# A change to a kernel

A Trainium2 kernel in raw Bass. Each change is traced through the code before it is run; then its result is given, and at the end why.

## The inputs

From the reference program:

~~~python
D_MODEL = 1024
BATCH = 1
SEQ = 512
DEPTH = 2
N_META = 16
N_MIXERS = 3
CHUNK = 64
LEAD_PAD = (-N_META) % CHUNK
RMS_EPS = 1e-6
D_FF = 4 * D_MODEL
GDN_QK_HEADS = 8
GDN_V_HEADS = 16
GDN_HEAD_DIM = 128
GDN_CONV = 4
GDN_QK_DIM = GDN_QK_HEADS * GDN_HEAD_DIM
GDN_V_DIM = GDN_V_HEADS * GDN_HEAD_DIM
GDN_CONV_DIM = 2 * GDN_QK_DIM + GDN_V_DIM
GDN_IN = GDN_CONV_DIM + GDN_V_DIM + 2 * GDN_V_HEADS
MLSTM_HEADS = 8
MLSTM_QK_DIM = D_MODEL // 2
MLSTM_V_DIM = D_MODEL
MLSTM_DQK = MLSTM_QK_DIM // MLSTM_HEADS
MLSTM_DV = MLSTM_V_DIM // MLSTM_HEADS
MLSTM_IN = 2 * MLSTM_QK_DIM + 2 * MLSTM_V_DIM + 2 * MLSTM_HEADS
GATE_SOFTCAP = 15.0
MLA_HEADS = 16
MLA_NOPE = 64
MLA_ROPE = 32
MLA_QK = MLA_NOPE + MLA_ROPE
MLA_V = 64
MLA_Q_RANK = 384
MLA_KV_RANK = 256
MLA_IN = MLA_Q_RANK + MLA_KV_RANK + MLA_ROPE
ROPE_THETA = 10000.0
Q_BLOCK = 128
N_GDN_LAYERS = len(range(0, DEPTH, N_MIXERS))
N_MLSTM_LAYERS = len(range(1, DEPTH, N_MIXERS))
DEPTH_2 = 1
CTX_LEN = 256
def setup_inputs(seed=0):
    out = dict(first_inputs(seed))
    for name, value in second_inputs(seed + 1).items():
        if name != "x":
            out[name + "_2"] = value
    return out
def setup_inputs(seed=0):
    import zlib
    import numpy as np
    out = dict(_drawn_inputs(seed))
    spreads = {}
    factors = {'gdn_norm': 3.801,
     'mlstm_norm': 8.0,
     'ctx_2': 5.472,
     'c_ctx_2': 8.0,
     'b_mod_2': 3.922,
     'norm1_g_2': 8.0,
     'norm2_g_2': 22.69,
     'ret_log_rate_2': 32.576,
     'ret_gn_g_2': 25.42,
     'q_norm_g_2': 8.0,
     'k_norm_g_2': 8.0,
     'final_norm_g_2': 7.536}
    for name, (base, spread) in spreads.items():
        noise = np.random.default_rng([zlib.crc32(name.encode()), seed]).standard_normal(out[name].shape)
        drawn = base * np.exp(spread * noise) if base else spread * noise
        out[name] = jnp.asarray(drawn.astype(out[name].dtype))
    for name, factor in factors.items():
        out[name] = (out[name] * factor).astype(out[name].dtype)
    return out
~~~

## The kernel

This version passes the check below. Parts that the changes do not touch are left out, as marked.

~~~python
from contextlib import ExitStack
import numpy as np
import concourse.bass as bass
from concourse import mybir
F32 = mybir.dt.float32
F32R = mybir.dt.float32r
U32 = mybir.dt.uint32
ALU = mybir.AluOpType
ACT = mybir.ActivationFunctionType
P = 128
D = 1024
KT = D // P
N_META, SEQ, CTX = 16, 512, 256
# ... lines 14 to 30 left out
RH = 4
AH, AKV, AHD = 8, 2, 64
KEYS = SEQ + CTX
# ... lines 34 to 70 left out
SB_CONST = SB_H + KT * T * 4
CONST_BYTES = 5376
SB_XA = SB_CONST + CONST_BYTES
X_BYTES = KT * T * 4
SB_XB = SB_XA + 2 * X_BYTES
SB_G = SB_XB + 2 * X_BYTES
SB_END = 229368
# ... lines 78 to 93 left out
def build_program(nc, A, out):
    with ExitStack() as ctx:
        sems = {}
        def S(name):
            if name not in sems:
                sems[name] = ctx.enter_context(nc.semaphore(name))
            return sems[name]
        def at(name, shape, offset, dt=F32):
            assert offset + int(np.prod(shape[1:])) * 4 <= SB_END, (name, offset)
            return nc.alloc_sbuf_tensor_at(name, shape, dt, offset=offset)
        class Region:
            def __init__(self, start, end):
                self.next, self.end = start, end
            def take(self, name, shape, dt=F32):
                t = at(name, shape, self.next, dt)
                self.next += -(-int(np.prod(shape[1:])) * 4 // 32) * 32
                assert self.next <= self.end, (name, self.next - self.end)
                return t
# ... lines 112 to 127 left out
        xb_hi = at("xb_hi", [P, KT, T], SB_XB, F32R)
        xb_lo = at("xb_lo", [P, KT, T], SB_XB + X_BYTES, F32R)
        ps = ctx.enter_context(nc.psum_tensor("ps", [P, 8, 512], F32))
# ... lines 131 to 135 left out
        def head_roots(name, offset):
            return at(name + "_root", [P, T], offset), at(name + "_hi", [P, T], offset + T * 4, F32R), at(name + "_lo", [P, T], offset, F32R)
# ... lines 138 to 207 left out
        LATE = [(0, N_META, SEQ)]
# ... lines 209 to 221 left out
        def flat(x, pieces):
            a = pieces[0][1]
            return x[:, a:a + pieces[0][2] * len(pieces)]
# ... lines 225 to 332 left out
        def dve_norm_rows(dve, turn, pieces, scale=1):
# ... lines 334 to 511 left out
        def dve_two_layers(dve, base, first, groups, pieces, scale=None, beside=None, rows=None, scaled=None, biased=False):
# ... lines 513 to 554 left out
        def dve_down(dve, evac, hb, j, pieces, scale=None, split=True, scaled=None):
# ... lines 556 to 575 left out
            pe.sem_inc(S("head_all"), 2)
# ... lines 577 to 758 left out
            dve.tensor_scalar(misc[0:GH, 1:2], misc[0:GH, 0:1], -1.0, None, ALU.mult).then_inc(S("gates_d"), 1)
            dve.tensor_tensor(gt_a[0:GH, :], gt_a[0:GH, :], gt_r2[0:GH, :], ALU.add).then_inc(S("gates_d"), 1)
            dve.wait_ge(S("gates_d"), 2)
            dve.tensor_scalar(gt_g[0:GH, 0:T], gt_a[0:GH, :], misc[0:GH, 1:2], None, ALU.mult).then_inc(S("gates_d"), 1)
# ... lines 763 to 767 left out
            dve.tensor_scalar(g_row[32:32 + GH, 0:T], gt_r2[32:32 + GH, :], -1.0, None, ALU.mult).then_inc(S("gates_d"), 1)
# ... lines 769 to 780 left out
            dve.tensor_copy(g_tok[0:CH, 4, :], ps[0:CH, 6, 0:P]).then_inc(S("gates_d"), 1)
# ... lines 782 to 988 left out
            pe.sem_inc(S("head_all"), 16)
# ... lines 990 to 1008 left out
        def act_gdn(act):
            def half(t):
# ... lines 1011 to 1030 left out
                for l in range(MERGES):
# ... lines 1032 to 1043 left out
                    if l == 0 and t == HALVES - 1:
# ... lines 1045 to 1048 left out
                        act.activation(on_row[0:8, 4 * CH:T], ps[0:8, 5, 0:T - 4 * CH], ACT.Copy).then_inc(S("head_st"), 8)
# ... lines 1050 to 1053 left out
                for x, g in groups_of(t):
                    act.wait_ge(S("g_o"), nth(t, x))
                    act.activation(qkv[:, 16 + 4 * g:20 + 4 * g, chunk_cols(t)], four_of(4 * x + 3, P), ACT.Copy).then_inc(S("g_oev"), 1)
# ... lines 1057 to 1090 left out
        def dve_gdn(dve):
# ... lines 1092 to 1095 left out
            def small_inverses(t):
# ... lines 1097 to 1101 left out
                for n, k in enumerate((2, 1)):
# ... lines 1103 to 1110 left out
                    dve.tensor_tensor(rest[:, :, :, k + 1:4], rest[:, :, :, k + 1:4], product, ALU.add).then_inc(S("g_sb"), 1)
# ... lines 1112 to 1114 left out
            def merge(s, b, wait, step):
                def part(at_):
                    at_ += (BLK + 1) * 2 * s * b
                    return g_X[0:X_ROWS, at_:at_ + BLK * s].rearrange("p (i c) -> p i c", c=BLK)[:, :, 0:s]
# ... lines 1119 to 1127 left out
                else:
                    dve.tensor_reduce(to, product, mybir.AxisListType.X, ALU.add).then_inc(S("g_sb"), 1)
# ... lines 1130 to 1155 left out
            def half(t):
# ... lines 1157 to 1164 left out
                if t == HALVES - 1:
                    dve.wait_ge(S("head_sums"), 16 + 4)
                    for x in range(2):
                        dve.tensor_scalar(head_stat[0:CH, 0:72].rearrange("p (t x q) -> p t x q", x=2, q=4)[:, :, x, :],
                                          ps[0:CH, 4 * x + 1, SQ_AT:SQ_AT + 36].rearrange("p (t q) -> p t q", q=4), 1.0 / P, EPS,
                                          ALU.mult, ALU.add).then_inc(S("g_sb"), 1)
# ... lines 1171 to 1220 left out
        def pool_differences(pool, t):
# ... lines 1222 to 1224 left out
            for x in range(2):
                d = heads4(g_D[t % 2], x)
                pool.tensor_tensor(d, d, g_neg[0:CH, None, :].to_broadcast([CH, 4, CH]), ALU.add).then_inc(S("g_dif"), 1)
# ... lines 1228 to 1368 left out
        def act_gdn_out(act):
# ... lines 1370 to 1374 left out
            for t in range(N_Z, 2 * N_Z):
                if t == N_Z + 4:
                    act.wait_ge(S("head_sums"), 32)
                    act.activation(on_row[0:8, 4 * CH:T], ps[0:8, 6, 0:T - 4 * CH], ACT.Copy).then_inc(S("head_st"), 8)
# ... lines 1379 to 1387 left out
        def dve_gdn_out(dve):
# ... lines 1389 to 1393 left out
            def low(t):
                hi, lo = (xa_hi, xa_lo) if t < KT else (xb_hi, xb_lo)
                dve.wait_ge(S("two_hi"), t + 1)
                dve.scalar_tensor_tensor(lo[:, t % KT, :], qkv[:, 16 + t, 0:T], prm("gdn_norm", 0), hi[:, t % KT, :].bitcast(F32),
                                         ALU.mult, ALU.subtract).then_inc(S("two_lo"), 1)
# ... lines 1399 to 1507 left out
        GDN_A, GDN_D, GDN_P = 8, 12, 1
# ... lines 1509 to 1525 left out
        def act_mls_gates(act):
            act.wait_ge(S("gates_d"), GDN_D + 1)
            act.wait_ge(S("gates_z"), 4)
            for a, x in ((0, c_i), (32, c_f)):
                x = x[a:a + MH, 0:T]
                act.activation(x, x, ACT.Tanh, bias=misc[a:a + MH, 2:3], scale=1.0 / GATE_CAP).then_inc(S("gates_a"), 1)
            f, ln = c_f[32:40, 0:T], c_ln[32:40, 0:T]
            act.wait_ge(S("gates_a"), GDN_A + 2)
            act.activation(ln, f, ACT.Abs, scale=GATE_CAP).then_inc(S("gates_a"), 1)
            act.wait_ge(S("gates_a"), GDN_A + 3)
            act.activation(ln, ln, ACT.Exp, scale=-1.0).then_inc(S("gates_a"), 1)
            act.wait_ge(S("gates_a"), GDN_A + 4)
            act.activation(ln, ln, ACT.Ln, bias=1.0).then_inc(S("gates_a"), 1)
        def act_mls_gates_rows(act):
            act.wait_ge(S("gates_d"), GDN_D + 26)
            act.activation(c_R1[32:40, :], c_t[0:8, :], ACT.Exp).then_inc(S("gates_a"), 1)
            act.activation(c_R1[64:72, :], c_cum[0:8, :], ACT.Exp, scale=-1.0).then_inc(S("gates_a"), 1)
            act.activation(c_R2[32:40, :], c_f[0:8, :], ACT.Exp).then_inc(S("gates_a"), 1)
            act.activation(c_kp[0:8, :], c_kp[0:8, :], ACT.Exp).then_inc(S("gates_a"), 1)
        def dve_mls_gates(dve):
            dve.wait_ge(S("set"), 8 + 7)
            dve.wait_ge(S("gates_a"), GDN_A + 2)
            dve.tensor_scalar(c_i[0:8, 0:T], c_i[0:8, 0:T], GATE_CAP, None, ALU.mult).then_inc(S("gates_d"), 1)
            dve.tensor_scalar(c_mn[32:40, 0:T], c_f[32:40, 0:T], GATE_CAP, 0.0, ALU.mult, ALU.min).then_inc(S("gates_d"), 1)
            dve.wait_ge(S("gates_a"), GDN_A + 5)
            dve.wait_ge(S("gates_d"), GDN_D + 3)
            dve.tensor_tensor(c_mn[32:40, :], c_mn[32:40, :], c_ln[32:40, :], ALU.subtract).then_inc(S("gates_d"), 1)
# ... lines 1553 to 1558 left out
            dve.tensor_tensor(c_i[0:8, :], c_i[0:8, :], c_cum[0:8, :], ALU.subtract).then_inc(S("gates_d"), 1)
# ... lines 1560 to 1570 left out
            dve.tensor_scalar(c_R1[0:8, :], c_M[0:8, :], -1.0, None, ALU.mult).then_inc(S("gates_d"), 1)
            dve.tensor_tensor(by_chunk(c_t[0:8, :]), c_mp[0:8, 0:NCH, None].to_broadcast([8, NCH, CH]), by_chunk(c_M[0:8, :]),
                              ALU.subtract).then_inc(S("gates_d"), 1)
            dve.tensor_tensor(c_cum[0:8, :], c_cum[0:8, :], c_M[0:8, :], ALU.add).then_inc(S("gates_d"), 1)
            dve.tensor_tensor(by_chunk(c_f[0:8, :]), by_chunk(c_i[0:8, :]), top.to_broadcast([8, NCH, CH]), ALU.subtract)\
                .then_inc(S("gates_d"), 1)
            dve.tensor_tensor(c_kp[0:8, :], c_mp[0:8, 0:NCH], top.rearrange("p n t -> p (n t)"), ALU.subtract).then_inc(S("gates_d"), 1)
            dve.tensor_copy(c_R2[0:8, :], c_i[0:8, :]).then_inc(S("gates_d"), 1)
# ... lines 1579 to 1667 left out
        def pe_mls_rows(pe):
# ... lines 1669 to 1675 left out
            for n in range(8):
# ... lines 1677 to 1681 left out
                mm.then_inc(S("head_all"), 1)
        def act_mls(act):
            def values(i):
                act.activation(c_vst[:, :, :], chunk_of(ml[:, 8:16], i), ACT.Copy).then_inc(S("c_vst"), 1)
# ... lines 1686 to 1689 left out
            def chunk(i, last):
                for x in range(2):
                    act.wait_ge(S("c_d0"), i * 4 + 2 * x + 2)
                    act.activation(c_B1[x][0:CH], c_B1[x][0:CH], ACT.Exp).then_inc(S("c_e"), 1)
                if i:
                    squares(i - 1)
                for x in range(2):
                    act.wait_ge(S("v_turned"), GDN_HALVES + i * 2 + x + 1)
                    act.activation(c_VA[x][0:CH, :, 0:P], four(4 * x, P, CH), ACT.Copy).then_inc(S("v_copied"), 1)
# ... lines 1699 to 1710 left out
        def dve_mls(dve):
# ... lines 1712 to 1716 left out
            for i in range(NCH):
                for x in range(2):
                    n = i * 2 + x + 1
                    dve.wait_ge(S("c_nm"), n)
                    dve.tensor_tensor(c_B1[x][0:CH], four(4 * x, CH, CH), tok(i, 0, x, CH), ALU.add).then_inc(S("c_d0"), 1)
# ... lines 1722 to 1791 left out
        def act_mls_out(act):
# ... lines 1793 to 1799 left out
            for t in range(8):
                act.wait_ge(S("gated_y"), t + 1)
                act.activation(flat(xb_hi[:, t], LATE), flat(mh_y[:, t % 2], LATE), ACT.Copy, scale=prm("mls_norm", t)).then_inc(S("gated_hi"), 1)
            act_mod(act)
            act_down(act, HalfBlock(HB_MLS_OUT), 3, LATE, ("out_ev", 2), scaled=lambda k: prm("ffn_norm1", k))
        def dve_mls_out(dve):
# ... lines 1806 to 1816 left out
            dve.tensor_tensor(lo, root_, hi.bitcast(F32), ALU.subtract).then_inc(S("head_lo"), 1)
            dve.wait_ge(S("c_og"), NCH)
            def gated(t):
                dve.wait_ge(S("head_all"), 32 + 2 + t + 1)
                if t >= 2:
                    dve.wait_ge(S("gated_lo"), t - 1)
                dve.tensor_tensor(flat(mh_y[:, t % 2], LATE), ml[:, 8 + t, N_META:T], ps[:, 4 + t % 4, 0:SEQ], ALU.mult).then_inc(S("gated_y"), 1)
            def low(t):
                dve.wait_ge(S("gated_hi"), t + 1)
                dve.scalar_tensor_tensor(flat(xb_lo[:, t], LATE), flat(mh_y[:, t % 2], LATE), prm("mls_norm", t), flat(xb_hi[:, t], LATE).bitcast(F32),
                                         ALU.mult, ALU.subtract).then_inc(S("gated_lo"), 1)
# ... lines 1828 to 1832 left out
            for j in range(4):
                dve_down(dve, "out_ev", HalfBlock(HB_MLS_OUT + j), j, LATE, scaled=(3, lambda k: prm("ffn_norm1", k)))
        def pe_mls_out(pe):
            for j in range(4):
                pe_hb(pe, HalfBlock(HB_MLS_OUT + j), xb_hi, xb_lo, LATE, "out_ev", 2 * j, per_k=("gated_lo", 0) if j == 0 else None)
        TOK = [(0, 0, SEQ)]
        CTXP = [(0, 0, CTX)]
        b2_r = Region(SB_G, SB_END)
        b_rope = b2_r.take("b_rope", [P, 4, SEQ])
        b2_r = Region(SB_G + 4 * 2 * T * 2, SB_END)
        b_q = b2_r.take("b_q", [P, RH, SEQ])
        b_kv = b2_r.take("b_kv", [P, RH, 2 * KEYS])
        B_G_AT = b2_r.next
        b_g = b2_r.take("b_g", [P, RH, SEQ])
        b_qk = b2_r.take("b_qk", [P, 6, SEQ])
        b_av = b2_r.take("b_av", [P, KEYS])
        b_ctx_at = b2_r.next
        b_ctx = b2_r.take("b_ctx", [P, KT, CTX])
        b_mod = b2_r.take("b_mod", [P, MOD_GROUPS, 12])
        b_modc = b2_r.take("b_modc", [P, MOD_GROUPS, 4])
        mod_r = b2_r.take("mod_r", [P, 16])
        b_gain = b2_r.take("b_gain", [P, 3, KT])
        bc_r = Region(b_ctx_at, b_ctx_at + KT * CTX * 4)
        b_pos = bc_r.take("b_pos", [P, 2, SEQ])
        b_lpos = bc_r.take("b_lpos", [P, 2, 2])
        b_dec = bc_r.take("b_dec", [P, 2, RH, 2])
        b_lg = bc_r.take("b_lg", [P, 2 * RH])
        b_e, b_s, b_big = (bc_r.take("b_" + n, [P, 2 * RH]) for n in ("e", "s", "big"))
# ... lines 1861 to 1864 left out
        mod_x = at("mod_x", [P, 2, D], SB_G)
        assert md_r.next <= b_ctx_at
        ctx_sq = at("ctx_sq", [P, KT, CTX], SB_G + (KT + 6) * T * 4)
        bc_hi = at("bc_hi", [P, KT, CTX], SB_XB, F32R)
        bc_lo = at("bc_lo", [P, KT, CTX], SB_XB + KT * CTX * 4, F32R)
        bt_r = Region(SB_XB + 2 * KT * CTX * 4, SB_G)
        b_tau = bt_r.take("b_tau", [P, 2, SEQ + 3 * P])
        b_perm = bt_r.take("b_perm", [P, 2, P])
# ... lines 1873 to 1883 stand in the diff
        rr_r = Region(B_G_AT - (RH - 1) * 2 * KEYS * 4, B_G_AT)
        hn_roots = head_roots("hn", rr_r.next)
        rr_r.next += 2 * T * 4
        hn_sq = rr_r.take("hn_sq", [P, 6, T])
        hn_st = [rr_r.take(f"hn_st{c}", [P, P], F32R) for c in range(2)]
        ret_y = at("ret_y", [P, SEQ], SB_G)
        a_kd = at("a_kd", [P, AKV, KEYS], SB_G + SEQ * 4)
        a_vt = bc_r.take("a_vt", [P, KEYS // P, P])
        aa_r = Region(SB_XA, rt_r.next)
        a_qst = [at("a_qst0", [P, SEQ], rt_r.next), aa_r.take("a_qst1", [P, SEQ])]
        rn_roots = head_roots("rn", aa_r.next)
        rn_sq = aa_r.take("rn_sq", [P, RH, T])
        a_vst = aa_r.take("a_vst", [P, KEYS // P, AHD])
        a_p = [aa_r.take(f"a_p{c}", [P, KEYS]) for c in range(2)]
        a_mx, a_nm, a_sum, a_inv = ([aa_r.take(f"a_{n}{c}", [P, 1]) for c in range(2)] for n in ("mx", "nm", "sum", "inv"))
        a_pT = [at(f"a_pT{y}", [P, KEYS // P, SEQ], SB_G + 4 * 2 * T * 2 + RH * SEQ * 4 + y * KEYS // P * SEQ * 4) for y in range(2)]
        a_pT2 = aa_r.take("a_pT2", [P, KEYS // P, SEQ])
        MOD_SUMS = 16
        MOD_LOADS = 6
        def act_mod(act):
            act.dma_start(b_ctx[:, :, :], A["ctx_in"]).then_inc(S("in"), 16)
            act.dma_start(mod_c[:, :, :], A["c_in"]).then_inc(S("in"), 16)
        def act_mod_c(act):
# ... lines 1907 to 1959 left out
        def dve_gains(dve, which, known):
            dve.wait_ge(S("mod_d"), known)
            for n in which:
                scale, g = ((mod_tiles("scale1"), "norm1_g"), (b_modc[:, 2:4, :], "norm1_g"), (mod_tiles("scale2"), "norm2_g"))[n]
                w = scale.shape[2]
                dve.scalar_tensor_tensor(b_gain[:, n, :].rearrange("p (a b) -> p a b", b=w), scale, 1.0,
                                         prm(g).rearrange("p (a b) -> p a b", b=w), ALU.add, ALU.mult).then_inc(S("mod_d"), 1)
# ... lines 1967 to 1989 left out
        def pe_b2_factors(pe, i):
# ... lines 1991 to 1993 left out
            for c in range(2):
# ... lines 1995 to 1998 left out
                mm.then_inc(S("head_all"), 1)
# ... lines 2000 to 2009 left out
        def act_b2_head_rows(act, i):
            for c in range(2):
                act.wait_ge(S("head_all"), HEAD_BASE + 2 * i + c + 1)
                t = 2 * i + c
                act.activation(hn_st[c][0:HEADS].rearrange("p (y t) -> p y t", y=2),
                               ident[0:HEADS, 2 * t:2 * t + 2][:, :, None].to_broadcast([HEADS, 2, P // 2]), ACT.Copy).then_inc(S("head_st"), 1)
        def dve_b2_head_stats(dve):
            x = head_stat[:, 0:HEADS * SEQ // P]
            dve.wait_ge(S("head_sums"), HEAD_BASE + 6)
            dve.tensor_scalar(x, ps[:, 4, 0:HEADS * SEQ // P], 1.0 / AHD, EPS, ALU.mult, ALU.add).then_inc(S("head_inv"), 1)
            dve.wait_ge(S("head_inv"), 2 * HEAD_TURN + 1)
            dve.reciprocal(x, x).then_inc(S("head_inv"), 1)
        def dve_b2_head_low(dve):
            root_, hi, lo = (x[0:HEADS, 0:SEQ] for x in hn_roots)
            dve.wait_ge(S("head_rstd"), 2 * HEAD_TURN + 2)
            dve.tensor_tensor(lo, root_, hi.bitcast(F32), ALU.subtract).then_inc(S("head_lo"), 1)
        def dve_b2_scaled(dve, i):
            for c in range(2):
                t = 2 * i + c
                dve.wait_ge(S("head_all"), HEAD_BASE + t + 3)
# ... lines 2030 to 2058 left out
        def act_b2_in(act, first, last):
            for t in range(first, last):
# ... lines 2061 to 2079 left out
                if ctx_to is not None:
                    act.wait_ge(S("tiles_done"), (HB_B2_IN * 2 + t + 1))
                    act.activation(ctx_to, ps[:, 6 + t % 2, 0:CTX], ACT.Copy).then_inc(S("ctx_ev"), 1)
# ... lines 2083 to 2099 left out
        def dve_b2_in(dve, first, last):
            for t in range(first, last):
# ... lines 2102 to 2117 left out
                if 14 <= t <= 17:
                    dve_rope(dve, 2 * t - 23)
                    dve_rope(dve, 2 * t - 22)
                if t == 18:
                    dve_att_keys(dve)
# ... lines 2123 to 2128 stand in the diff
            dve_norm_rows(dve, 4, LATE)
            dve.wait_ge(S("shift_one"), 1)
            dve.wait_ge(S("norm_r"), RAW_TURNS.index(4) + 1)
        def pool_b2_in(pool):
            pool.memset(b_qk[:, 5, CTX:SEQ], 0.0).then_inc(S("set"), 1)
        MLS_A, MLS_D = GDN_A + 9, GDN_D + 27
        def act_decay_rates(act):
            act.wait_ge(S("in"), IN_ALL)
            act.activation(b_e[:, :], prm("ret_rate"), ACT.Exp).then_inc(S("gates_a"), 1)
            act.wait_ge(S("gates_a"), MLS_A + 1)
            act.activation(b_lg[:, :], b_e[:, :], ACT.Ln, bias=1.0, scale=-1.0).then_inc(S("gates_a"), 1)
        def act_decays(act):
            act.wait_ge(S("gates_d"), MLS_D + N_SERIES + 6)
            act.activation(b_dec[:, :, :, :], b_dec[:, :, :, :], ACT.Exp).then_inc(S("gates_a"), 1)
        N_SERIES = 8
        def dve_decays(dve):
            dve.wait_ge(S("in"), IN_ALL)
            dve.wait_ge(S("gates_a"), MLS_A + 2)
            dve.tensor_scalar(b_big[:, :], b_e[:, :], 0.0625, None, ALU.is_ge).then_inc(S("gates_d"), 1)
            dve.tensor_scalar(b_s[:, :], b_e[:, :], 1.0 / N_SERIES, None, ALU.mult).then_inc(S("gates_d"), 1)
            for n in range(N_SERIES - 1, 0, -1):
                dve.wait_ge(S("gates_d"), MLS_D + N_SERIES - n + 1)
                dve.scalar_tensor_tensor(b_s[:, :], b_s[:, :], 1.0 / n, b_e[:, :], ALU.add, ALU.mult).then_inc(S("gates_d"), 1)
            dve.wait_ge(S("gates_d"), MLS_D + N_SERIES + 1)
            dve.tensor_tensor(b_lg[:, :], b_lg[:, :], b_s[:, :], ALU.add).then_inc(S("gates_d"), 1)
            dve.wait_ge(S("gates_d"), MLS_D + N_SERIES + 2)
            dve.tensor_tensor(b_lg[:, :], b_lg[:, :], b_big[:, :], ALU.mult).then_inc(S("gates_d"), 1)
            dve.wait_ge(S("gates_d"), MLS_D + N_SERIES + 3)
            dve.tensor_tensor(b_lg[:, :], b_lg[:, :], b_s[:, :], ALU.subtract).then_inc(S("gates_d"), 1)
            dve.wait_ge(S("gates_d"), MLS_D + N_SERIES + 4)
            for d in range(2):
                dve.tensor_tensor(b_dec[:, d], b_lg[:, d * RH:(d + 1) * RH, None].to_broadcast([P, RH, 2]),
                                  b_lpos[:, d, None, :].to_broadcast([P, RH, 2]), ALU.mult).then_inc(S("gates_d"), 1)
# ... lines 2162 to 2178 left out
        def dve_rope(dve, n):
# ... lines 2180 to 2188 left out
            dve.tensor_tensor(x, rope_c[:, n % 2], rope_s[:, n % 2], ALU.subtract).then_inc(S("rope_o"), 1)
        def pool_ret(pool):
            with pool.Fori(0, RH // 2) as i:
                for x in range(2):
                    q = b_q[:, bass.ds(i * 2 + x, 1), :].rearrange("p a t -> p (a t)")
                    pool.wait_ge(S("r_qe"), i * 4 + (2 * x + 2))
# ... lines 2195 to 2203 stand in the diff
                        n = RH * d + 2 * i + x
                        act.activation(r_qd[x][d][:, :], b_pos[:, d, :], ACT.Exp, scale=b_lg[:, n:n + 1]).then_inc(S("r_qe"), 1)
                    act.wait_ge(S("r_t"), i * 2 + (x + 1))
                    act.activation(r_tt[x][:, :], r_tt[x][:, :], ACT.Exp).then_inc(S("r_te"), 1)
            def values(i):
                for x in range(2):
                    act.wait_ge(S("v_turned"), i * 2 + (MLS_HALVES + x + 1))
                    act.activation(r_vT[x][:, :, :], ps[:, 4 * x, :].rearrange("p (a t) -> p a t", a=4), ACT.Copy).then_inc(S("v_copied"), 1)
            for i in range(RH // 2):
                for part in (values, decays) if i == 0 else (decays, values):
                    part(i)
                for x in range(2):
                    act.wait_ge(S("r_sd"), i * 2 + (x + 1))
                    act.activation(r_S[x][:, :, :], ps[:, 4 * x, 0:2 * P].rearrange("p (a t) -> p a t", a=2), ACT.Copy).then_inc(S("r_S"), 1)
                if i == 0:
                    act_split(act, HalfBlock(HB_B2_OUT + 1))
                for x in range(2):
# ... lines 2221 to 2233 stand in the diff
                    dve.wait_ge(S("r_cT"), i * 2 + (x + 1))
                    for d in range(2):
                        w = b_dec[:, d, 2 * i + x, :][:, :, None].to_broadcast([P, 2, P])
# ... lines 2237 to 2244 stand in the diff
                for j in range(4):
                    for x in range(2):
                        dve.wait_ge(S("qk"), i * 8 + (MLS_HALVES + 2 * j + x + 1))
                        if j == 0:
                            dve.wait_ge(S("r_tab"), i * 2 + (x + 1))
                        dve.tensor_tensor(r_w[x][:, j, :], ps[:, 4 * x + 2 + j % 2, :], r_tt[x][:, (3 - j) * P:(3 - j) * P + SEQ], ALU.mult)\
# ... lines 2251 to 2267 left out
        def pe_ret(pe, join):
            pe.sem_inc(S("r_o"), 2)
# ... lines 2270 to 2280 left out
            for i in range(RH // 2):
# ... lines 2282 to 2296 left out
                for x in range(2):
                    pe.wait_ge(S("r_S"), i * 2 + (x + 1))
# ... lines 2299 to 2304 left out
                    mm.then_inc(S("r_o"), 1)
        RET_TURN, RET_BASE = 4, 46
# ... lines 2307 to 2311 left out
        def pe_ret_sums(pe):
            for t in range(RH):
                pe.wait_ge(S("head_sq"), RET_BASE + t + 1)
# ... lines 2315 to 2318 left out
        def dve_ret_stats(dve):
            x = head_stat[:, 0:RH * RET_CHUNKS]
            dve.wait_ge(S("head_sums"), RET_BASE + RH)
            dve.tensor_scalar(x, ps[:, 7, 0:RH * RET_CHUNKS], 1.0 / P, EPS, ALU.mult, ALU.add).then_inc(S("head_inv"), 1)
# ... lines 2323 to 2329 left out
        def act_ret_roots(act):
            act.activation(head_one[0:RH, 0:RH], ident[0:RH, 0:RH], ACT.Copy).then_inc(S("head_st"), 1)
            act.wait_ge(S("head_rows"), RET_TURN + 1)
            for to in rn_roots[:2]:
                act.activation(to[0:RH, 0:SEQ], ps[0:RH, 7, :], ACT.Sqrt).then_inc(S("head_rstd"), 1)
        def dve_ret_low(dve):
            root_, hi, lo = (x[0:RH, 0:SEQ] for x in rn_roots)
            dve.wait_ge(S("head_rstd"), 2 * RET_TURN + 2)
            dve.tensor_tensor(lo, root_, hi.bitcast(F32), ALU.subtract).then_inc(S("head_lo"), 1)
        def pe_ret_factor(pe, t):
            if t == 0:
                pe.wait_ge(S("head_lo"), RET_TURN + 1)
                pe.wait_ge(S("head_st"), RET_BASE + 1)
            else:
                pe.wait_ge(S("head_out"), RET_BASE + t + 2)
# ... lines 2345 to 2347 left out
            mm.then_inc(S("head_all"), 1)
        def dve_ret_scaled(dve, t):
            dve.wait_ge(S("head_all"), RET_BASE + t + 3)
# ... lines 2351 to 2356 left out
        def act_att_values(act):
            act.wait_ge(S("at_vT"), 1)
            for n, m in ((0, 4), (1, 2)):
                act.activation(a_vt[:, 4 * n:4 * n + m, :], ps[:, 5 + 2 * n, 0:m * P].rearrange("p (a t) -> p a t", a=m), ACT.Copy)\
                    .then_inc(S("at_keys"), 1)
        def dve_att_keys(dve):
            dve.wait_ge(S("rope_o"), len(ROPES))
            for kv in range(AKV):
                for y in range(2):
                    to, at_ = slice(64 * y, 64 * y + 64), slice(64 * kv, 64 * kv + 64)
                    dve.tensor_copy(a_kd[to, kv, 0:CTX], b_qk[at_, 5, 0:CTX])
# ... lines 2368 to 2374 stand in the diff
            return a_pT2 if y == 0 and it % 2 else a_pT[y]
        def pool_att_queries(pool, it, y):
            if it:
                pool.wait_ge(S("at_s"), 8 * it - 4 + 4 * y)
            pool.tensor_tensor(a_qst[y][:, :], b_qk[:, it, :], b_half[:, y:y + 1].to_broadcast([P, SEQ]), ALU.mult).then_inc(S("at_q"), 1)
        def pool_att(pool):
            for it in range(N_IT):
                for y in range(2):
                    if it or y:
                        pool_att_queries(pool, it, y)
                pool.wait_ge(S("at_o"), it * 2 + 2)
                pool.tensor_copy(a_vst[:, :, :], a_vt[:, :, it // 2 * AHD:it // 2 * AHD + AHD]).then_inc(S("at_q"), 1)
        def pe_att(pe):
            pe.sem_inc(S("at_o"), 2)
            pe.sem_inc(S("at_T"), 2)
            def scores(n):
                it, y, b = unit(n)
                pe.wait_ge(S("at_q"), it * 3 + y + 1)
                pe.wait_ge(S("at_e"), n + 1)
                for m in range(2):
                    mm = pe.matmul(ps[:, 2 * (n % 2) + m, 0:KEYS // 2], a_qst[y][:, b * P:(b + 1) * P],
                                   a_kd[:, it // 2, m * (KEYS // 2):(m + 1) * (KEYS // 2)], start=True, stop=True)
                mm.then_inc(S("at_s"), 1)
            def transposes(n):
                pe.wait_ge(S("at_n"), n + 1)
                pe.wait_ge(S("at_pT"), n + 1)
                for t in range(KEYS // P):
                    mm = pe.transpose(ps[:, 4 + t // 3, (t % 3) * P:(t % 3 + 1) * P], a_p[n % 2][:, t * P:(t + 1) * P], ident[:, :])
                mm.then_inc(S("at_T"), 1)
            def values(it, tiles):
                if tiles[0] == 0:
                    pe.wait_ge(S("at_q"), it * 3 + 3)
                    pe.wait_ge(S("at_lo"), it + 1)
                    pe.wait_ge(S("at_pT"), it * 8 + 9)
                for t in tiles:
                    for y in range(2):
                        mm = pe.matmul(ps[64 * y:64 * y + 64, 6, :], a_vst[:, t, :], probs(it, y)[:, t, :], start=(t == 0),
                                       stop=(t == KEYS // P - 1))
                if tiles[-1] == KEYS // P - 1:
                    mm.then_inc(S("at_o"), 2)
            scores(0)
            scores(1)
            for n in range(N_UNIT):
                if n + 2 < N_UNIT:
                    scores(n + 2)
                transposes(n)
                if n == 0:
                    pe_ret_sums(pe)
                if n == 1:
                    pe_ret_rows(pe)
                if 3 <= n < 3 + RH:
                    pe_ret_factor(pe, n - 3)
                if n >= 8 and n % 8 < 3:
                    values(n // 8 - 1, (2 * (n % 8), 2 * (n % 8) + 1))
            values(N_IT - 1, range(KEYS // P))
        def act_att(act):
            act.sem_inc(S("at_e"), 2)
            act.sem_inc(S("at_pT"), 1)
            def exps(n):
                c = n % 2
                act.wait_ge(S("at_m"), n + 1)
                act.wait_ge(S("at_T"), n + 1)
                act.activation(a_p[c][:, :].rearrange("p (a t) -> p a t", a=2), ps[:, 2 * c:2 * c + 2, 0:KEYS // 2], ACT.Exp,
                               bias=a_nm[c][:, 0:1], scale=AHD ** -0.5, accum_out=a_sum[c][:, 0:1]).then_inc(S("at_e"), 1)
            def high(it):
                act.wait_ge(S("at_o"), it * 2 + 4)
                act.activation(flat(xb_hi[:, it + RH], LATE), ps[:, 6, :], ACT.Copy).then_inc(S("at_hi"), 1)
            for t in range(RH):
                act_ret_squares(act, t)
            exps(0)
            for n in range(N_UNIT):
                it, y, b = unit(n)
                if n + 1 < N_UNIT:
                    exps(n + 1)
                if n >= GATED and (n - GATED) % GATED_STEP == 1 and (n - GATED) // GATED_STEP < RH:
                    t = (n - GATED) // GATED_STEP
                    act.wait_ge(S("gated_y"), t + (KT + 1))
                    act.activation(flat(xb_hi[:, t], LATE), ret_y[:, :], ACT.Copy).then_inc(S("gated_hi"), 1)
                if n % 8 == 4 and it:
                    high(it - 1)
                act.wait_ge(S("at_T"), n + 3)
                if b == 0 and it:
                    act.wait_ge(S("at_o"), it * 2 + 2 * y)
                act.activation(probs(it, y)[:, :, b * P:(b + 1) * P].rearrange("p (n a) t -> p n a t", n=2),
                               ps[:, 4:6, 0:KEYS // 2].rearrange("p n (a t) -> p n a t", t=P), ACT.Copy).then_inc(S("at_pT"), 1)
                if n == 2:
                    act_ret_roots(act)
            high(N_IT - 1)
        def dve_att(dve):
            def low(it):
                dve.wait_ge(S("at_hi"), it + 1)
                dve.tensor_tensor(flat(xb_lo[:, it + RH], LATE), ps[:, 6, :], flat(xb_hi[:, it + RH], LATE).bitcast(F32), ALU.subtract)\
                    .then_inc(S("at_lo"), 1)
            dve.sem_inc(S("at_lo"), 1)
            for n in range(N_UNIT + 1):
                it = n // 8
                if n == 2:
                    dve_ret_stats(dve)
                if n == 4:
                    dve_ret_low(dve)
                if 5 <= n < 5 + RH:
                    dve_ret_scaled(dve, n - 5)
                if n >= GATED and (n - GATED) % GATED_STEP == 0 and (n - GATED) // GATED_STEP < RH:
                    t = (n - GATED) // GATED_STEP
                    dve.wait_ge(S("head_out"), RET_BASE + t + 3)
                    dve.wait_ge(S("gated_lo"), t + KT)
                    dve.tensor_tensor(ret_y[:, :], b_q[:, t, :], b_g[:, t, :], ALU.mult).then_inc(S("gated_y"), 1)
                if n >= GATED and (n - GATED) % GATED_STEP == GATED_STEP - 1:
                    t = (n - GATED) // GATED_STEP
                    dve.wait_ge(S("gated_hi"), t + (KT + 1))
                    dve.tensor_tensor(flat(xb_lo[:, t], LATE), ret_y[:, :], flat(xb_hi[:, t], LATE).bitcast(F32), ALU.subtract)\
                        .then_inc(S("gated_lo"), 1)
                if n < N_UNIT:
                    c = n % 2
                    dve.wait_ge(S("at_s"), n + 1)
                    dve.tensor_reduce(a_mx[c][:, 0:1], ps[:, 2 * c:2 * c + 2, 0:KEYS // 2], mybir.AxisListType.XY, ALU.max)\
                        .then_inc(S("at_mx"), 1)
                    dve.wait_ge(S("at_mx"), n + 1)
                    dve.tensor_scalar(a_nm[c][:, 0:1], a_mx[c][:, 0:1], -AHD ** -0.5, None, ALU.mult).then_inc(S("at_m"), 1)
                if n:
                    c = (n - 1) % 2
                    dve.wait_ge(S("at_e"), n + 2)
# ... lines 2497 to 2503 stand in the diff
            for j in range(4):
                pe_hb(pe, HalfBlock(HB_B2_OUT + j), xb_hi, xb_lo, LATE, "out_ev", KT + 2 * j)
        def act_b2_out(act):
            act_shift_high(act, "shift2")
            act_down(act, HalfBlock(HB_B2_OUT), 6, LATE, ("out_ev", KT + 2), scaled=lambda k: gain_col(2, k))
        def dve_b2_out(dve):
            dve_shift_low(dve, "shift2", 1)
            for j in range(4):
                dve_down(dve, "out_ev", HalfBlock(HB_B2_OUT + j), j, LATE, lambda k: mod_col("gate1", k), scaled=(6, lambda k: gain_col(2, k)))
        def dve_final(dve):
            dve_norm_stats(dve, 7, LATE, bank=4)
            dve.wait_ge(S("norm_all"), 8)
            for k in range(KT):
                x = cols(h[:, k], LATE)
                dve.scalar_tensor_tensor(x, x, prm("final_g", k), root(LATE), ALU.mult, ALU.mult).then_inc(S("norm_y"), 1)
        def sp_final(sp):
            for k in range(KT):
                sp.wait_ge(S("norm_y"), KT + k + 1)
                sp.dma_start(out[:, k, :], flat(h[:, k], LATE)).then_inc(S("out"), 16)
# ... lines 2523 to 2579 left out
        def _(act):
# ... lines 2581 to 2588 left out
            def high(tiles):
                for k in tiles:
                    act.wait_ge(S(f"x_in{k // 2}"), 16)
                    act.activation(xa_hi[:, k], h[:, k], ACT.Copy, scale=prm("attn_norm0", k)).then_inc(S("norm_hi"), 1)
# ... lines 2593 to 2786 left out
~~~

## The check

Each version is built for the chip and then run in the instruction-level simulator with its race detector on. The run must end, and the outputs must be finite and agree with the reference within bounds. A version can fail by a data race, a semaphore race, a deadlock, NaN or inf, wrong values, a read of memory that it has not written, or a refusal by the build. The simulator fills memory that was never written with NaN and refuses most reads of bytes that still belong to an earlier tile. The race detector takes semaphore waits and drains, with what follows from them, as order. Queue order serves between TensorE's matmuls and transposes, except in the row-tile case below; on another engine it does not order a compute instruction's write after an earlier compute instruction's read, whatever the distance. It also counts as data races, when nothing orders them, two engines on one PSUM bank and 32-partition quadrant, reads included; two matmuls from different row tiles of one tiling mode into one bank and quadrant; and two Pool instructions in which different Q7 cores both read or both write the same 16 partitions, the cores being counted from each operand's start partition. A wait on an engine's compute instruction covers its earlier compute instructions. Most reads of SBUF or PSUM bytes last written under another tensor's name are refused, padding included.

## Change 1, to the kernel above

~~~diff
--- before.py
+++ after.py
@@ -1873,11 +1873,13 @@
         b_centre = bt_r.take("b_centre", [P, P])
         r_qd = [[bt_r.take(f"r_qd{x}{d}", [P, SEQ]) for d in range(2)] for x in range(2)]
         b2_y = at("b2_y", [P, 2, 2 * SH], bt_r.next - 4 * SEQ * 4)
-        r_w = [at(f"r_w{x}", [P, 4, SEQ], SB_XB + x * 4 * SEQ * 4) for x in range(2)]
+        rd_r = Region(SB_XB, SB_XB + 2 * KT * CTX * 4)
+        r_tt = [rd_r.take(f"r_tt{x}", [P, SEQ + 3 * P]) for x in range(2)]
+        r_w = [rd_r.take("r_w0", [P, 4, SEQ]), at("r_w1", [P, 4, SEQ], SB_XA)]
         rt_r = Region(SB_XA + 2 * 2 * KEYS * 4, SB_XB)
-        r_tt, r_vT, r_ck, r_cv, r_S = ([rt_r.take(f"r_{n}{x}", [P] + w) for x in range(2)]
-                                             for n, w in (("tt", [SEQ + 3 * P]), ("vT", [4, P]), ("ck", [2, 2, P]),
-                                                          ("cv", [2, P]), ("S", [2, P])))
+        rt_r.next += 2 * (SEQ + 3 * P) * 4
+        r_vT, r_ck, r_cv, r_S = ([rt_r.take(f"r_{n}{x}", [P] + w) for x in range(2)]
+                                 for n, w in (("vT", [4, P]), ("ck", [2, 2, P]), ("cv", [2, P]), ("S", [2, P])))
         rr_r = Region(B_G_AT, B_G_AT + RH * SEQ * 4)
         rope_c = rr_r.take("rope_c", [P, 2, SEQ])
         rope_s = rr_r.take("rope_s", [P, 2, SEQ])
@@ -2123,6 +2125,8 @@
                     dve.scalar_tensor_tensor(b_centre[:, :], ones[:, :], -1.0 / P, ident[:, :], ALU.mult, ALU.add).then_inc(S("set"), 1)
                 if t == 19:
                     dve_decays(dve)
+                if t >= 20:
+                    dve_ret_table(dve, 0, t - 20)
         def dve_b2_rows(dve):
             dve.memset(rstd[:, SHIFT_COLS], 1.0).then_inc(S("shift_one"), 1)
             dve_norm_stats(dve, 4, LATE)
@@ -2195,9 +2199,30 @@
                     pool.sem_inc(S("pool_steps"), 1)
                     for d in range(2):
                         pool.tensor_tensor(r_qd[x][d][:, :], r_qd[x][d][:, :], q, ALU.mult).then_inc(S("q_decayed"), 1)
+        def dve_ret_table(dve, i, x):
+            lg = [b_lg[:, RH * d + 2 * i + x:RH * d + 2 * i + x + 1] for d in range(2)]
+            if i:
+                dve.wait_ge(S("r_o"), i * 2 + (x + 1))
+            else:
+                dve.wait_ge(S("gates_d"), MLS_D + N_SERIES + 5)
+            dve.tensor_scalar(r_tt[x][:, :], b_tau[:, 0, :], lg[0], None, ALU.mult).then_inc(S("r_t0"), 1)
+            dve.wait_ge(S("r_t0"), i * 2 + (x + 1))
+            dve.scalar_tensor_tensor(r_tt[x][:, :], b_tau[:, 1, :], lg[1], r_tt[x][:, :], ALU.mult, ALU.add).then_inc(S("r_t"), 1)
         def act_ret(act):
             act.sem_inc(S("r_out"), 2)
+            def first_decays():
+                for x in range(2):
+                    act.wait_ge(S("r_t"), x + 1)
+                    act.activation(r_tt[x][:, :], r_tt[x][:, :], ACT.Exp).then_inc(S("r_te"), 1)
+                for x in range(2):
+                    act.wait_ge(S("r_o"), x + 1)
+                    for d in range(2):
+                        n = RH * d + x
+                        act.activation(r_qd[x][d][:, :], b_pos[:, d, :], ACT.Exp, scale=b_lg[:, n:n + 1]).then_inc(S("r_qe"), 1)
             def decays(i):
+                if i == 0:
+                    first_decays()
+                    return
                 for x in range(2):
                     act.wait_ge(S("r_o"), i * 2 + (x + 1))
                     for d in range(2):
@@ -2221,13 +2246,6 @@
                     act.wait_ge(S("r_o"), i * 2 + (x + 3))
                     act.activation(b_q[:, 2 * i + x, :], ps[:, 4 * x + 1, :], ACT.Copy).then_inc(S("r_out"), 1)
         def dve_ret(dve):
-            def tables(i):
-                for x in range(2):
-                    lg = [b_lg[:, RH * d + 2 * i + x:RH * d + 2 * i + x + 1] for d in range(2)]
-                    dve.wait_ge(S("r_o"), i * 2 + (x + 1))
-                    dve.tensor_scalar(r_tt[x][:, :], b_tau[:, 0, :], lg[0], None, ALU.mult).then_inc(S("r_t0"), 1)
-                    dve.wait_ge(S("r_t0"), i * 2 + (x + 1))
-                    dve.scalar_tensor_tensor(r_tt[x][:, :], b_tau[:, 1, :], lg[1], r_tt[x][:, :], ALU.mult, ALU.add).then_inc(S("r_t"), 1)
             def context(i):
                 for x in range(2):
                     c = ps[:, 4 * x + 1, :].rearrange("p (a l t) -> p a l t", a=2, l=2)
@@ -2237,8 +2255,10 @@
                         dve.tensor_tensor(r_ck[x][:, d], c[:, 0], w, ALU.mult)
                     dve.tensor_copy(r_cv[x][:, :, :], c[:, 1]).then_inc(S("r_c"), 1)
             for i in range(RH // 2):
-                for part in (context, tables) if i == 0 else (tables, context):
-                    part(i)
+                if i:
+                    for x in range(2):
+                        dve_ret_table(dve, i, x)
+                context(i)
                 for x in range(2):
                     dve.wait_ge(S("r_te"), i * 2 + (x + 1))
                     dve.tensor_tensor(r_tt[x][:, 3 * P:4 * P], r_tt[x][:, 3 * P:4 * P], ident[:, :], ALU.add).then_inc(S("r_tab"), 1)
@@ -2368,7 +2388,7 @@
                     dve.tensor_copy(a_kd[to, kv, CTX:KEYS], b_qk[at_, 4, :])
         N_IT = 2 * AKV
         N_UNIT = 8 * N_IT
-        GATED, GATED_STEP = 10, 5
+        GATED, GATED_STEP = 9, 4
         def unit(n):
             return n // 8, n % 8 // 4, n % 4
         def probs(it, y):
@@ -2497,7 +2517,7 @@
                     dve.reciprocal(a_inv[c][:, 0:1], a_sum[c][:, 0:1]).then_inc(S("at_r"), 1)
                     dve.wait_ge(S("at_r"), n)
                     dve.tensor_scalar(a_p[c][:, :], a_p[c][:, :], a_inv[c][:, 0:1], None, ALU.mult).then_inc(S("at_n"), 1)
-                if n % 8 == 5 and it:
+                if n % 8 == 6 and it:
                     low(it - 1)
             low(N_IT - 1)
         def pe_b2_out(pe):
~~~

### Trace

1. The diff, hunk by hunk.
- Hunk 1: `r_tt` moves from `rt_r` to `SB_XB` (region `rd_r`, the bytes of `bc_hi`/`bc_lo`); `r_w[0]` follows it in `rd_r`; `r_w[1]` moves to `SB_XA`; `rt_r.next` skips the old `r_tt` bytes.
- Hunk 2: `dve_b2_in` calls `dve_ret_table(dve, 0, t - 20)` for `t >= 20`; touches `r_tt`, `b_tau`, `b_lg`, `gates_d`, `r_t0`, `r_t`.
- Hunk 3: new `dve_ret_table`; for `i == 0` the `r_o` wait becomes `gates_d >= MLS_D + N_SERIES + 5`. New `first_decays` on ACT does the `r_tt` Exps before the `r_qd` Exps.
- Hunk 4: `tables` leaves `dve_ret`, with its `r_o` and `r_t0` waits.
- Hunk 5: `dve_ret` builds tables only for `i > 0`.
- Hunk 6: `GATED, GATED_STEP` 10, 5 become 9, 4; touches `ret_y`, `gated_y/hi/lo`, `head_out`.
- Hunk 7: `low(it - 1)` moves from `n % 8 == 5` to `6`; PSUM bank 6, `at_hi`, `at_lo`.

2. Space. `rd_r` holds 2·8·256·4 = 16384 bytes. Each `r_tt` is (512 + 384)·4 = 3584; two take 0..7168; `r_w0` takes 8192 and ends at 15360, inside 16384. `r_w1` covers `SB_XA`..+8192, below `rt_r`'s start at 2·2·768·4 = 12288. The skip of 7168 leaves `r_vT`, `r_ck`, `r_cv`, `r_S` and `a_qst0` at their old addresses. No assert fires.

3. What do the new `r_tt` bytes overlay? `bc_hi` is `[P, KT, CTX]` at `SB_XB`, 1024 bytes per k. `r_tt[0]` (0..3584) covers k = 0..3 in part; `r_tt[1]` (3584..7168) covers the rest of k = 3 and k = 4..6. `bc_hi` is float32r context input, and `act_b2_in` evacuates a context product: `if ctx_to is not None: ... ps[:, 6 + t % 2, 0:CTX]`. So TensorE reads `bc_hi` for the tiles that have a context part. The matmuls and the list of those tiles are left out.

4. When is `r_tt` first written? Before: in `dve_ret`, after `context(0)` and `r_o >= x + 1`, met by `pe.sem_inc(S("r_o"), 2)` at the head of `pe_ret`; the bytes at `SB_XB` were first overwritten by `r_w` after a `qk` wait, behind all input matmuls. Now: at t = 20 for x = 0 and t = 21 for x = 1. The tile count fits 22: b_q 4, b_kv 8, b_g 4, b_qk 4 + 1, b_av 1, so `t - 20` stays within the two-entry list. The only printed wait in the new path is `gates_d`, the DVE's own chain plus ACT's decay rates.

5. Can TensorE still read `bc_hi` at t = 20 or 21? The printed rope calls end at t = 17 (`2*17 - 22 = 12`) and `dve_att_keys` at t = 18 waits `rope_o >= len(ROPES)`, then copies `b_qk[at_, 5, 0:CTX]`, the context keys. So keys, context keys included, are finished by t = 18. `b_centre` is written into `bt_r` and `dve_decays` runs at t = 19. That leaves the four `b_g` tiles for t = 18..21: `rope_c` and `rope_s` lie at `B_G_AT`, on `b_g`'s bytes, so `b_g` can be written only after the last rope at t = 17. `b_g` has shape `[P, RH, SEQ]`, no context columns. Every tile with a context part is therefore at t ≤ 17, and tiles 18..21 do not need `bc_hi`.

6. Is the write ordered after those reads? `act_b2_in` takes `tiles_done >= HB_B2_IN*2 + t + 1` as the sign that tile t's context product is complete, so the increment follows the `bc_hi` matmuls. The new call stands at the end of trip t = 20, after the DVE's evacuation part of that trip (lines 2102 to 2117, left out). A PSUM evacuation of any tile ≥ 17 waits on a TensorE increment at or after the last context matmul; the Trainium skill, "PSUM — Partial Sum Buffer", states that matmuls start and complete in program order. The wait itself is not printed; the printed lines show no reader of `bc_hi` left at t = 20.

7. The `gates_d` count. With base `MLS_D`: two increments, seven series steps (9 = N_SERIES + 1), three `b_lg` updates (12 = N_SERIES + 4), two `b_dec` products (13, 14). The new wait is for 13: it covers the last `b_lg` write at 12. All these increments come from the DVE in queue order, so 13 has one meaning; ACT's wait for N_SERIES + 6 = 14 agrees with the count. `dve_decays` is issued at t = 19, ahead of the wait, so no hang.

8. `b_tau` is now read at t = 20. Its writer is left out. It lies in `bt_r`, above `bc_lo`, and `dve_decays` at t = 19 waits `in >= IN_ALL` before reading `b_lpos`. A load counted on `in` is covered by that wait; the printed lines show no later writer.

9. Counts on `r_t0`, `r_t`, `r_te`, `r_qe`. t = 20: `r_t0` 1, wait 1, `r_t` 1; t = 21: 2, 2, 2. i = 1: waits `r_o >= 3, 4`, `r_t0 >= 3, 4`, as before. `first_decays` waits `r_t >= 1, 2`, gives `r_te` 1, 2, then `r_qe` 1, 2 for x = 0 and 3, 4 for x = 1, matching Pool's `i*4 + 2x + 2`. `r_o >= x + 1` is kept for `r_qd`. The second table write follows `r_o >= 3 + x`, behind the matmuls that consumed `r_w`, hence behind the DVE's reads of `r_tt`.

10. `r_w[1]` at `SB_XA`. Written after `qk >= ...`, a TensorE increment in `pe_ret`, later than the input matmuls that read the `xa` operands. What occupies `SB_XA`..+12288 during retention is left out: the offset is 2·2·KEYS·4, the size of two `[P, 2*KEYS]` rows, and `b_rope` reserves 4·2·T·2 bytes at `SB_G`. No printed tensor lives there until `aa_r`. `a_qst1` (offset 0) is written by Pool in `pool_att_queries(0, 1)` with no wait, and it now overlays `r_w1`, read by TensorE in `pe_ret`. What stands between `pool_ret` and `pool_att` is left out. `a_qst0` sits above `r_S`, on bytes free of retention data, and `if it or y` shows it is written early; `a_qst1` is held back, which points to a join between the phases (`pe_ret(pe, join)`). The question stays open on unprinted lines. `rn_sq` follows `r_out` through ACT's own `r_o` waits.

11. Gating schedule. N_UNIT = 32. DVE gate at n = 9, 13, 17, 21 (t = 0..3); ACT copy at n = 10, 14, 18, 22; DVE low where (n − 9) % 4 == 3: n = 12, 16, 20, 24, 28, 32, and this branch has no `< RH` guard. Before: (n − 10) % 5 == 4 gives 14, 19, 24, 29 only, since 34 > 32. Now n = 28 gives t = 19 // 4 = 4 and n = 32 gives t = 5.

12. Following n = 28: `dve.wait_ge(S("gated_hi"), t + (KT + 1))` needs 13. `gated_hi` receives 8 in `act_mls_out` and 4 in `act_att` (guard `< RH`), total 12, matching t = 3's wait of 12. No printed line raises it further. The DVE stops; `at_m` 29 never comes, ACT stops in `exps(28)`, TensorE on `at_n`.

13. `low(it - 1)` at n = 14, 22: needs `at_hi`, given by ACT at n = 12, 20; TensorE needs `at_lo >= it + 1` at n = 16, 24. No cycle; the n = 30 call is never reached.

14. Weighing. The overlays of steps 5, 6, 8 and 10 come earlier but show no fault on printed lines; `a_qst1` over `r_w1` is the possible race. The unmet `gated_hi >= 13` at n = 28 is certain on every schedule. The forecast is a deadlock.

Verdict before the run: it deadlocks (chance of passing: 2 in 100).

### Result

The version deadlocked.

~~~text
DeadlockException: Deadlock detected!
simulate(): machine quiescent with 17 timeline(s) still parked — deadlock:
  core 0 I-1031: parked on SemWait { wait: SyncWait { sync_type: semaphore, id: 111, ant_name: Some("stage_PE"), wait_mode: sem_ge_imm, wait_value: Some(4), wait_reg: None }, receive_overhead_ns: 8 }
  core 0 I-18769: parked on SemWait { wait: SyncWait { sync_type: semaphore, id: 248, ant_name: Some("at_n"), wait_mode: sem_ge_imm, wait_value: Some(28), wait_reg: None }, receive_overhead_ns: 12 }
  core 0 I-21022: parked on SemWait { wait: SyncWait { sync_type: semaphore, id: 104, ant_name: Some("w_lo"), wait_mode: sem_ge_reg, wait_value: None, wait_reg: Some("SP_tmp_556") }, receive_overhead_ns: 0 }
  core 0 I-3196: parked on SemWait { wait: SyncWait { sync_type: semaphore, id: 213, ant_name: Some("at_m"), wait_mode: sem_ge_imm, wait_value: Some(29), wait_reg: None }, receive_overhead_ns: 4 }
  core 0 I-6994: parked on SemWait { wait: SyncWait { sync_type: semaphore, id: 193, ant_name: Some("gated_hi"), wait_mode: sem_ge_imm, wait_value: Some(13), wait_reg: None }, receive_overhead_ns: 7 }
[cut]
~~~

## Trying a fix

Steps 11 and 12 found it: the parked `gated_hi` wait for 13 is that unguarded low branch at n = 28; `at_m` 29 and `at_n` 28 follow from it. The repair gives the branch the `< RH` guard that its two printed companions have, keeping 9 and 4. The message is cut.

~~~diff
--- before.py
+++ after.py
@@ -2500,5 +2500,5 @@
                     dve.wait_ge(S("gated_lo"), t + KT)
                     dve.tensor_tensor(ret_y[:, :], b_q[:, t, :], b_g[:, t, :], ALU.mult).then_inc(S("gated_y"), 1)
-                if n >= GATED and (n - GATED) % GATED_STEP == GATED_STEP - 1:
+                if n >= GATED and (n - GATED) % GATED_STEP == GATED_STEP - 1 and (n - GATED) // GATED_STEP < RH:
                     t = (n - GATED) // GATED_STEP
                     dve.wait_ge(S("gated_hi"), t + (KT + 1))
~~~

The branch now runs at n = 12, 16, 20 and 24 only, for t = 0 to 3, and asks `gated_hi` for 9 to 12, all of which arrive. `gated_lo` gains four, as before the change. No space or other count moves. The risk left open by the trace is a race: `a_qst1` or `rn_sq` over `r_w1`, or `r_tt` over `bc_hi`, whose ordering rests partly on unprinted lines. A pass is likely. Chance of passing: 78 in 100.

The patched version passed the check.

The pass confirms that four firings, at n = 12, 16, 20 and 24, let the run end with agreeing outputs, and that the feared overlays raised no race in the simulator; the patched version was not run on a chip. The guard cures the fault: it removes a wait that no increment could meet and two low passes past the last of the `RH` tiles. It adds no order and gives up nothing, since 9 and 4 stay.

## Why change 1 failed

The rule comes from the code: a wait value must be reachable by the increments issued. With `GATED, GATED_STEP = 10, 5` the low branch would next have fired at n = 34, past the last trip n = 32; the loop's end alone protected the passing kernel. A chip would hang too: the Trainium skill, "Debugging Trainium Hangs", names unsatisfiable semaphore waits as a cause of hangs.

The trace in hindsight. Steps 11 and 12 decided it, and both hold. Two slips changed nothing. Step 4 calls `gates_d` the only printed wait in the new path, but the `r_t0` wait in `dve_ret_table` is printed too; it stands after the first write to `r_tt`, so it does not order that write. Step 10 gives `b_rope` 4·2·T·2 = 8448 bytes, but `b_rope` takes 4·SEQ·4 = 8192; 8448 is the offset at which the next region starts.

Steps 5, 6, 8 and 10 rested on left-out lines; step 5's tile order was inferred. The patched version keeps the early `r_tt` writes, the `b_tau` read and `a_qst1` over `r_w1`, and it ran to its end with the race detector on. So the possible race of step 10 is none that the check finds, though the lines that order it remain unprinted.

To carry over. When a start or stride constant of a modulo-scheduled branch changes, list every trip on which each branch using it fires, up to the last. Compare each wait value with the total increments, above all where one branch lacks the bound its siblings carry.
